# A change to a kernel

A Trainium2 kernel in raw Bass. Each change is traced through the code before it is run; then its result is given, and at the end why.

## The inputs

From the reference program:

~~~python
D_MODEL = 1024
BATCH = 1
SEQ = 512
DEPTH = 2
CHUNK = 64
Q_BLOCK = 128
N_BUCKETS = 32
MAX_DISTANCE = 128
EPS = 1e-6
A_HEADS = D_MODEL // 256
A_QK_DIM = 64
A_V_DIM = 2 * A_QK_DIM
A_WIDTH = A_HEADS * A_V_DIM
CONV_CH = D_MODEL // 2
CONV_WIDTH = 31
EVEN_IN = 3 * A_WIDTH + 2 * CONV_CH
GLA_HEADS = 4
GLA_KEY = D_MODEL // 2
GLA_VAL = D_MODEL
GLA_DK = GLA_KEY // GLA_HEADS
GLA_DV = GLA_VAL // GLA_HEADS
GATE_RANK = 16
GATE_TAU = 16.0
ODD_IN = 2 * GLA_KEY + 2 * GLA_VAL + GATE_RANK
PEER_HEADS = 8
N_KEYS = 128
N_EXPERTS = N_KEYS * N_KEYS
PEER_TOPK = 16
PEER_KEY_DIM = 256
PEER_HALF = PEER_KEY_DIM // 2
TOKEN_BLOCK = 128
kernel_name = "hybrid_diffattn_conformer_gla_peer"
_drawn_inputs = setup_inputs
def setup_inputs(seed: int = 0) -> dict:
    key = jax.random.key(seed)
    ks = iter(jax.random.split(key, 32))
    f32 = jnp.float32
    n_even = (DEPTH + 1) // 2
    n_odd = DEPTH // 2
    def nrm(shape, scale):
        return jax.random.normal(next(ks), shape, f32) * scale
    def gain(shape):
        return 1.0 + nrm(shape, 0.02)
    return {
        "x": nrm((BATCH, SEQ, D_MODEL), 1.0),
        "rel_bias": nrm((N_BUCKETS, A_HEADS), 0.1),
        "ln_mix": gain((DEPTH, D_MODEL)),
        "ln_ffn": gain((DEPTH, D_MODEL)),
        "even_w_in": nrm((n_even, D_MODEL, EVEN_IN), D_MODEL ** -0.5),
        "lam_q1": nrm((n_even, A_QK_DIM), 0.1),
        "lam_k1": nrm((n_even, A_QK_DIM), 0.1),
        "lam_q2": nrm((n_even, A_QK_DIM), 0.1),
        "lam_k2": nrm((n_even, A_QK_DIM), 0.1),
        "subln_g": gain((n_even, A_V_DIM)),
        "conv_w": nrm((n_even, CONV_WIDTH, CONV_CH), CONV_WIDTH ** -0.5),
        "conv_b": nrm((n_even, CONV_CH), 0.02),
        "conv_ln_g": gain((n_even, CONV_CH)),
        "conv_ln_b": nrm((n_even, CONV_CH), 0.02),
        "even_w_out": nrm((n_even, A_WIDTH + CONV_CH, D_MODEL), (A_WIDTH + CONV_CH) ** -0.5),
        "odd_w_in": nrm((n_odd, D_MODEL, ODD_IN), D_MODEL ** -0.5),
        "w_gate2": nrm((n_odd, GATE_RANK, GLA_KEY), GATE_RANK ** -0.5),
        "b_gate2": nrm((n_odd, GLA_KEY), 0.1),
        "gla_norm_g": gain((n_odd, GLA_DV)),
        "odd_w_out": nrm((n_odd, GLA_VAL, D_MODEL), GLA_VAL ** -0.5),
        "peer_w_query": nrm((DEPTH, D_MODEL, PEER_HEADS * PEER_KEY_DIM), D_MODEL ** -0.5),
        "peer_sub_keys": nrm((DEPTH, PEER_HEADS, 2, N_KEYS, PEER_HALF), PEER_HALF ** -0.5),
        "peer_u": nrm((DEPTH, N_EXPERTS, D_MODEL), D_MODEL ** -0.5),
        "peer_v": nrm((DEPTH, N_EXPERTS, D_MODEL), 0.25),
        "ln_final": gain((D_MODEL,)),
    }
def setup_inputs(seed=0):
    import zlib
    import numpy as np
    out = dict(_drawn_inputs(seed))
    spreads = {}
    factors = {'lam_q1': 63.302,
     'conv_ln_g': 2.825,
     'conv_ln_b': 3.035,
     'gla_norm_g': 14.551,
     'ln_final': 8.117,
     'ln_ffn': 3.034,
     'subln_g': 2.951}
    for name, (base, spread) in spreads.items():
        noise = np.random.default_rng([zlib.crc32(name.encode()), seed]).standard_normal(out[name].shape)
        drawn = base * np.exp(spread * noise) if base else spread * noise
        out[name] = __import__('jax').numpy.asarray(drawn.astype(out[name].dtype))
    for name, factor in factors.items():
        out[name] = (out[name] * factor).astype(out[name].dtype)
    return out
~~~

## The kernel

This version passes the check below. Parts that the changes do not touch are left out, as marked.

~~~python
import math
from contextlib import ExitStack
import numpy as np
import concourse.bass as bass
from concourse import mybir
F32 = mybir.dt.float32
BF16 = mybir.dt.bfloat16
U32 = mybir.dt.uint32
ALU = mybir.AluOpType
ACT = mybir.ActivationFunctionType
AX = mybir.AxisListType.X
P = 128
D = 1024
T = 512
KD = D // P
TT = T // P
EPS = 1e-6
HEADS = 4
DV = 128
QK = 64
CT = 4
# ... lines 22 to 24 left out
CHUNK = 64
# ... lines 26 to 28 left out
TAU = 16.0
PH = 8
TOPK = 16
NK = 128
REL = 640
TPG = 4
NG = NK // TPG
STREAM = 2 * NK
RING = 8
CHK = 32
GT = 1
TD = T - GT * P
DT = TT - GT
# ... lines 42 to 44 left out
NBUF = 5
NST = NCK - 2
# ... lines 47 to 53 stand in the diff
C_CONVW = C_SUBG + 1
C_CONVB = C_CONVW + CT * TAPS
C_LNG = C_CONVB + CT
C_LNB = C_LNG + CT
C_GLAG = C_LNB + CT
C_LAM = C_GLAG + 2
NCOL = C_LAM + 4
K_ID = 0
# ... lines 62 to 66 left out
A_RAW = 0
A_HI = 8192
A_LO = 12288
A_XS = 16384
# ... lines 71 to 76 left out
def build(nc, x_d, cols_d, const_d, hot_d, relb_d, wmix_d, wz_d, wg2_d, wq_d, u_d, ur0_d, ur1_d, v0_d, v1_d,
# ... lines 78 to 83 left out
    with ExitStack() as ctx:
        def sb(name, shape, dt=F32):
            return ctx.enter_context(nc.sbuf_tensor(name, shape, dt))
        def sem(name):
            return ctx.enter_context(nc.semaphore(name))
        x = sb("x_res", [P, TT, D])
        xnT = sb("xnT", [P, KD, T])
        xnh = sb("xnh", [P, KD, TD], BF16)
        xnl = sb("xnl", [P, KD, TD], BF16)
        cols = sb("cols", [P, NCOL])
# ... lines 94 to 96 left out
        epsc = sb("epsc", [P, 1])
# ... lines 98 to 100 left out
        ss = sb("ss", [P, TT])
        std = sb("std", [P, TT])
        rstd = sb("rstd", [P, TT])
# ... lines 104 to 115 left out
        ps = ctx.enter_context(nc.psum_tensor("ps", [P, 8, 512], F32))
# ... lines 117 to 128 left out
        ident = const[:, K_ID:K_ID + P]
        iota = const[:, K_IOTA:K_IOTA + P]
        ones = const[:, K_ONE:K_ONE + P]
        raw = [view(A_RAW + 4096 * s, TPG, D) for s in range(2)]
        rawf = [view(A_RAW + 4096 * s, TPG * D) for s in range(2)]
        wblk = [view(A_RAW + 4096 * s, KD, 512) for s in range(2)]
        hi = viewb(A_HI, RING, D)
        lo = viewb(A_LO, RING, D)
        xs = view(A_XS, TT, D)
# ... lines 138 to 148 left out
        m_cat = view(26752, KD, T)
        m_xs = view(26752, TT, D)
# ... lines 151 to 171 left out
        g_oT = view(32768, KD, T)
# ... lines 173 to 184 left out
        gbc = view(o + 4096, D)
# ... lines 186 to 209 left out
        chi = [viewb(at, TPG, TD) for at in c_at]
        clo = [viewb(at + TPG * TD // 2, TPG, TD) for at in c_at]
        f_g = view(0, D)
        f_y = view(4096, TT, D)
        consts_in = sem("consts_in")
        x_in = [sem(f"x_in{tt}") for tt in range(TT)]
        lnf_in = sem("lnf_in")
# ... lines 217 to 222 left out
        x_new = sem("x_new")
        prep = sem("prep")
        pool_prep = sem("pool_prep")
# ... lines 226 to 232 stand in the diff
        o_done = sem("o_done")
        o_free = sem("o_free")
        tr_done = sem("tr_done")
        tr_free = sem("tr_free")
# ... lines 237 to 246 left out
        conv_out = sem("conv_out")
# ... lines 248 to 261 left out
        kv_done = sem("kv_done")
        st_ready = sem("st_ready")
# ... lines 264 to 269 stand in the diff
        tile_used = sem("tile_used")
        gelu_done = sem("gelu_done")
# ... lines 272 to 290 left out
        clo_ready = sem("clo_ready")
        gbc_in = sem("gbc_in")
# ... lines 293 to 297 left out
        out_done = sem("out_done")
# ... lines 299 to 301 left out
        U0 = 20
        CONST_DMAS = 16 * 3
# ... lines 304 to 309 stand in the diff
            sp.dma_start(cols[:], cols_d).then_inc(consts_in, 16)
            sp.dma_start(relb[:], relb_d).then_inc(consts_in, 16)
            sp.dma_start(m_hot[0:32], hot_d).then_inc(hot_in, 16)
            for tt in range(TT):
                sp.dma_start(x[:, tt], x_d[tt * P:(tt + 1) * P]).then_inc(x_in[tt], 16)
            def block_load(b):
                if b >= 2:
                    sp.wait_ge(*used_at[b - 2])
                if b == Z_BLOCK:
                    sp.dma_start(wblk[b % 2][:, :, 0:RANK], wz_d).then_inc(w_in[b % 2], 16)
                else:
                    n = b if b < Z_BLOCK else b - 1
                    sp.dma_start(wblk[b % 2], wmix_d[n]).then_inc(w_in[b % 2], 16)
# ... lines 323 to 343 stand in the diff
                    sp.dma_start(grf[s], gate_d[g]).then_inc(gh_in[s], 16)
                for s in range(2):
                    sp.wait_ge(g_out[s], 16 * (NST // 2 * (L + 1) + 1))
                gates_load(NG - 2, 0)
                stream_load(v_d[L][:, NG - 2], NG, 0)
# ... lines 349 to 351 left out
                for s in range(2):
                    sp.wait_ge(h_out[s], 16 * ((NG // 2 - 1) * (L + 1) + 1))
                with sp.Fori(0, NG // 2 - 1) as i:
                    for s in range(2):
                        stream_load(v_d[L][:, i * 2 + s], i * 2 + (NG + 2 + s), s)
                        sp.wait_ge(clo_ready, i * 2 + (NG * L + s + 3))
# ... lines 358 to 387 left out
        def _(pool):
            pool.memset(m_up[:, :, 0:TAPS - 1], 0.0).then_inc(pool_prep, 1)
            def gather(L, g):
# ... lines 391 to 395 left out
                at = bass.IndirectOffsetOnAxis(ap=eidx[:, g % P:g % P + 1], axis=0)
                pool.indirect_dma_start(ring[n % NBUF], None, ur_d[L] if g < P else vr_d[L], at).then_inc(gat_in[n % NBUF], 16)
            for g in range(2 * P):
                gather(0, g)
            pool.wait_ge(tile_used, STREAM + RING)
# ... lines 401 to 405 left out
        def _(act):
# ... lines 407 to 409 left out
                act.dma_start(prime[s:s + 1], const_d[s:s + 1, 0:P]).then_inc(h_out[s], 16)
                act.dma_start(prime[2 + s:3 + s], const_d[s:s + 1, 0:P]).then_inc(g_out[s], 16)
# ... lines 412 to 431 stand in the diff
                unit[0] += 1
                act.wait_ge(p_done, j + 1)
# ... lines 434 to 443 stand in the diff
                            unit_out(m_up[:, 2 * n + c, TAPS - 1:])
# ... lines 445 to 449 left out
                def exps(u):
                    act.wait_ge(nm_ready, u + 1)
                    n = P * (u // HEADS + 1)
                    for s in range(2):
                        act.activation(m_e[u % 3][:, s, 0:n], m_e[u % 3][:, s, 0:n], ACT.Exp,
                                       bias=nmax[:, u, s:s + 1], accum_out=esum[:, u, s:s + 1]).then_inc(e_ready, 1)
# ... lines 456 to 461 left out
                def values_out(u):
# ... lines 463 to 467 left out
                    act.activation(m_junk, ps[:, 7 - 6 * (u % 2), 0:DV], ACT.Square,
                                   accum_out=hss[:, u:u + 1]).then_inc(ao_out, 1)
                exps(0)
                for u in range(16):
# ... lines 472 to 480 left out
                    if u == 8:
                        act.wait_ge(st_done, 2)
                        act.activation(m_std, ps[:, 0], ACT.Sqrt, bias=epsc[:], scale=1.0 / (CT * P)).then_inc(cstd_ready, 1)
                    if u == 11:
                        for ct in range(CT):
                            act.wait_ge(cn_ready, ct + 1)
                            act.activation(m_cat[:, CT + ct], m_y[:, ct], ACT.Silu, bias=cols[:, C_LNB + ct:C_LNB + ct + 1],
                                           scale=cols[:, C_LNG + ct:C_LNG + ct + 1]).then_inc(conv_out, 1)
                values_out(15)
                act.drain()
# ... lines 491 to 497 stand in the diff
                    unit[0] += 1
                    act.wait_ge(p_done, j + 1)
                    act.activation(g_rl[:, tt], ps[:, j % 2], ACT.Relu, scale=-1.0)
                    act.activation(g_ab[:, tt], ps[:, j % 2], ACT.Abs).then_inc(p_free, 1)
                act.drain()
                act.activation(g_ab, g_ab, ACT.Exp, scale=-1.0)
                act.drain()
                act.activation(g_ab, g_ab, ACT.Ln, bias=1.0).then_inc(lg_abs, 1)
# ... lines 506 to 512 left out
                act.activation(dcy[:].rearrange("p h c -> p (h c)"), ps[:, j % 2, 0:HEADS * NCH], ACT.Exp,
                               scale=-1.0 / TAU).then_inc(p_free, 1)
# ... lines 515 to 522 left out
                for tt in range(TT):
                    act.wait_ge(go_done, tt + 1)
                    for h in range(HEADS):
                        act.activation(g_junk, ps[:, 4 + 2 * (tt % 2) + h // 2, (h % 2) * DVG:(h % 2 + 1) * DVG],
# ... lines 527 to 532 stand in the diff
                act.wait_ge(tile_used, n + 1)
                act.activation(hi[:, s], raw[s // TPG][:, s % TPG], ACT.Copy).then_inc(hi_ready, 1)
# ... lines 535 to 543 stand in the diff
                    c = n // TPG
                    ahead(n + TPG)
                    if n % TPG == 0:
                        act.wait_ge(h_out[c % 2], 16 * ((NG // 2 - 1) * L + c // 2 + 1))
                    if between:
                        between(n // RING)
                    act.wait_ge(tile_used, T0 + n + 1 + RING)
                    act.activation(hst[c % 2][:, n % TPG], ps[:, n % 2, 0:TD], ACT.Gelu_apprx_tanh).then_inc(gelu_done, 1)
                def h_store(c):
                    act.wait_ge(gelu_done, NK * L + TPG * (c + 1) + 2)
                    act.dma_start(h_d[c], hsf[c % 2]).then_inc(h_out[c % 2], 16)
                def queries_out(h):
                    act.wait_ge(q_done, h + (PH * L + 1))
# ... lines 557 to 563 left out
                def gates_out(b):
                    c, at = b // 4, 2 + 2 * (b % 2)
# ... lines 566 to 574 left out
                def high(k):
                    s = k % 2
                    act.wait_ge(cf_ready, NG * L + k + 1)
                    act.wait_ge(tile_used, T0 + NK + TPG * (k + 1))
                    act.activation(chi[s].rearrange("p a b -> p (a b)"), hst[s].rearrange("p a b -> p (a b)"),
                                   ACT.Copy).then_inc(chi_ready, 1)
                for n in range(NK):
# ... lines 582 to 584 left out
                    if n >= TPG and n % TPG == 1 and n // TPG - 1 < NG - 2:
                        h_store(n // TPG - 1)
                    if n == NK // 2 + 3:
                        act.wait_ge(pick_tr, 3 * L + 1)
                        act.activation(pk[:, 0], ps[:, 6, 0:TD], ACT.Copy)
                        act.wait_ge(pick_tr, 3 * L + 2)
# ... lines 591 to 597 stand in the diff
                        high(k)
                    if k + 1 < NG:
                        for q in range(TPG):
                            ahead(NK + TPG * (k + 1) + q)
                    if k == HG_GROUP:
                        act.wait_ge(hg_ready, L + 1)
                        act.activation(hg, hg, ACT.Gelu_apprx_tanh).then_inc(hg_act, 1)
            mixer0()
# ... lines 606 to 612 stand in the diff
            dve.sem_inc(clo_ready, 2)
            dve.wait_ge(consts_in, CONST_DMAS)
            dve.memset(zeros[:], 0.0)
            dve.memset(epsc[:], EPS)
            dve.tensor_copy(iota_2[:], iota.unsqueeze(2).to_broadcast([P, P, 2]))
            dve.tensor_scalar(subg[:], cols[:, C_SUBG:C_SUBG + 1], 1.0 - LAM_INIT, None, ALU.mult)
            dve.tensor_tensor(lamp[:, 0:1], cols[0:QK, C_LAM:C_LAM + 1], cols[0:QK, C_LAM + 1:C_LAM + 2], ALU.mult)
            dve.tensor_tensor(lamp[:, 1:2], cols[0:QK, C_LAM + 2:C_LAM + 3], cols[0:QK, C_LAM + 3:C_LAM + 4], ALU.mult)
# ... lines 621 to 649 stand in the diff
                        dve.wait_ge(p_free, 4 * (ct // 2) + ct % 2 + 3)
                        u = m_up[:, ct, TAPS - 1:]
                        dve.tensor_tensor(u, u, m_sig[:, ct], ALU.mult)
                    for j in range(TAPS):
                        dve.drain()
                        for ct in pair:
# ... lines 656 to 688 left out
                for u in range(16):
# ... lines 690 to 703 left out
                    if u == 10:
                        for ct in range(CT):
                            dve.tensor_tensor(m_y[:, ct], m_y[:, ct], m_rs, ALU.mult).then_inc(cn_ready, 1)
# ... lines 707 to 709 left out
                for u in range(16):
                    a = m_ao[:, u // HEADS, (u % HEADS) * DV:(u % HEADS + 1) * DV]
                    dve.tensor_scalar(a, a, hrstd[:, u:u + 1], None, ALU.mult).then_inc(heads_ready, 1)
                for h in range(HEADS):
                    dve.wait_ge(tr_done, h + 1)
# ... lines 715 to 721 stand in the diff
                    dve.wait_ge(p_free, U0 + 1 + TT + HEADS + TT + 1 + tt + 1)
                    dve.tensor_tensor(g_k[:, tt], g_k[:, tt], g_dec[:, tt], ALU.mult).then_inc(kdec_ready, 1)
                for c in range(NCH):
                    for h in range(HEADS):
# ... lines 726 to 730 left out
                        else:
                            dve.wait_ge(st_ready, HEADS * (c - 1) + h + 1)
                            dve.scalar_tensor_tensor(g_st[:, c, h], g_st[:, c - 1, h], dcy[:, h, c:c + 1], kv,
                                                     ALU.mult, ALU.add).then_inc(st_ready, 1)
                for tt in range(TT):
                    dve.wait_ge(go_ss, HEADS * (tt + 1))
                    dve.wait_ge(p_free, U0 + 1 + TT + HEADS + TT + 1 + TT + 2 * TT + 2 * TT)
                    for b in range(2):
                        g = g_g[:, tt, b * 512:(b + 1) * 512]
                        dve.tensor_tensor(g, g, ps[:, 4 + 2 * (tt % 2) + b], ALU.mult).then_inc(go_out, 1)
# ... lines 741 to 743 left out
                for tt in range(TT):
                    for h in range(HEADS):
                        g = g_g[:, tt, h * DVG:(h + 1) * DVG]
                        dve.tensor_scalar(g, g, hrstd[:, tt * HEADS + h:tt * HEADS + h + 1], None,
                                          ALU.mult).then_inc(heads_ready, 1)
                for kd in range(KD):
                    dve.wait_ge(tr_done, HEADS + kd + 1)
# ... lines 751 to 756 stand in the diff
                dve.wait_ge(hi_ready, n + 1)
# ... lines 758 to 771 stand in the diff
                dve.tensor_tensor(xg, xg, gbc, ALU.mult)
# ... lines 773 to 779 left out
                def dots(count):
                    for _ in range(count):
                        if taken[0] < P:
                            row, g = taken_in()
                            dve.tensor_tensor_reduce(row, row, xg, 1.0, 0.0, ALU.mult, ALU.add,
                                                     hg[:, g:g + 1]).then_inc(gat_free, 1)
                            if taken[0] == P:
                                dve.drain().then_inc(hg_ready, 1)
# ... lines 788 to 793 left out
                for h in range(PH):
# ... lines 795 to 815 left out
                    for first, rows, width in ((0, 4, TOPK), (4, TOPK - 4, 4)):
                        a = val[:, :, 0, first:first + rows].unsqueeze(3).to_broadcast([P, TT, rows, width])
                        b = val[:, :, 1, 0:width].unsqueeze(2).to_broadcast([P, TT, rows, width])
                        at = 0 if first == 0 else 80
# ... lines 820 to 866 left out
                    at = slice(h * TOPK, (h + 1) * TOPK)
# ... lines 868 to 903 left out
                def scale(k):
                    s, g = k % 2, (k + NG - 2) % NG
                    if k < 2:
                        dve.wait_ge(gelu_done, NK * L + TPG * (g + 1) + 2)
                    dve.wait_ge(gh_in[s], (32 * (NG // 2) - 16) * L + 16 + 32 * (k // 2))
                    h4 = hst[s].rearrange("p q (c t) -> p q c t", t=CHK)
                    early = h4[:, :, 0:NST]
                    dve.tensor_tensor(early, early, gr[s].rearrange("p c q t -> p q c t"), ALU.mult)
                    dve.wait_ge(g_read, NB * (L + 1) + 2)
                    for c in range(2):
                        late = h4[:, :, NST + c]
                        dve.tensor_tensor(late, late, gst[c][:, g].rearrange("p (q t) -> p q t", q=TPG), ALU.mult)
                    dve.drain().then_inc(cf_ready, 1)
                def low(k):
                    dve.wait_ge(chi_ready, NG * L + k + 1)
                    dve.tensor_tensor(clo[k % 2], hst[k % 2], chi[k % 2], ALU.subtract).then_inc(clo_ready, 1)
                for n in range(NK // 2 + 3, NK):
# ... lines 921 to 942 stand in the diff
                        dots(V_DOTS - 1)
                    else:
                        if k == HG_GROUP:
                            dve.wait_ge(hg_act, L + 1)
                            dve.tensor_tensor(cf, hg, gt[:, 0], ALU.mult)
# ... lines 948 to 950 left out
                dve.drain().then_inc(x_new, 1)
                for tt in range(GT, TT):
# ... lines 953 to 969 stand in the diff
            pe.sem_inc(s_done, 1)
# ... lines 971 to 986 stand in the diff
                j = unit[0]
# ... lines 988 to 991 left out
            def by_columns(b, c, cols_of=P):
                arrived(b)
                bank = unit_bank()
                at = slice(c * P, c * P + cols_of)
                for kd in range(KD):
                    last = pe.matmul(bank[0:cols_of], wblk[b % 2][:, kd, at], xnT[:, kd], start=kd == 0, stop=kd == KD - 1)
                last.then_inc(p_done, 1)
            def by_tokens(b, tt):
                arrived(b)
                bank = unit_bank()
                at = slice(tt * P, (tt + 1) * P)
# ... lines 1003 to 1025 stand in the diff
                pe.wait_ge(hot_in, 16)
                for h in range(HEADS):
                    if h >= 2:
                        pe.wait_ge(tab_ready, h - 1)
# ... lines 1030 to 1036 stand in the diff
                for tt in range(TT):
                    by_tokens(4, tt)
                pe.wait_ge(p_free, U0)
                def logits(u):
# ... lines 1041 to 1044 left out
                    for s in range(2):
                        at = slice(s * QK, (s + 1) * QK)
# ... lines 1047 to 1073 left out
                for u in range(16):
# ... lines 1075 to 1079 left out
                    if u == 2:
                        pe.wait_ge(sq_ready, CT)
                        for ct in range(CT):
# ... lines 1083 to 1096 stand in the diff
                        if h >= 2 and tt == 0:
# ... lines 1098 to 1107 stand in the diff
                pe.wait_ge(p_free, unit[0])
                pe.wait_ge(wg2_in, 16)
# ... lines 1110 to 1131 left out
                for c in range(NCH):
                    at = slice((c % 2) * CHUNK, (c % 2 + 1) * CHUNK)
# ... lines 1134 to 1142 left out
                for tt in range(TT):
# ... lines 1144 to 1146 left out
                    for h in range(HEADS):
                        for c in range(2):
                            at = slice(c * CHUNK, (c + 1) * CHUNK)
# ... lines 1150 to 1153 left out
                for kd in range(KD):
                    for tt in range(TT):
                        pe.wait_ge(heads_ready, 16 + HEADS * tt + kd // 2 + 1)
                        if kd >= 2 and tt == 0:
# ... lines 1158 to 1168 stand in the diff
                    pe.wait_ge(lo_ready, n + 1)
                    pe.wait_ge(gelu_done, first + (NK * L + j + 1))
                    j %= RING
                    for kd in range(KD):
                        uh = hi[:, j, kd * P:(kd + 1) * P]
# ... lines 1174 to 1177 left out
                    last.then_inc(tile_used, 1)
                with pe.Fori(0, PH) as h:
                    tile(h * RING, 0)
                    pe.wait_ge(wq_in, h * 16 + 16 * (PH * L + 1))
                    for s in range(2):
                        at = slice(s * P, (s + 1) * P)
# ... lines 1184 to 1188 left out
                    for tt in range(TT):
                        for s in range(2):
                            at = (tt * 2 + s) % 4
# ... lines 1192 to 1209 left out
                def batch(first, b):
# ... lines 1211 to 1214 left out
                    for t in range(BT):
                        g = ps[:, 2 + 2 * (b % 2) + t // 4, (t % 4) * P:(t % 4 + 1) * P]
                        first, high, low = [k[:, t // 2, :, t % 2] for k in hot]
# ... lines 1218 to 1220 left out
                with pe.Fori(0, NB // RING) as i:
                    for j in range(RING):
                        tile(i * RING, B0 + j)
                        batch(i * RING, j)
                for j in range(RING):
                    tile(0, NK - RING + j)
# ... lines 1227 to 1255 stand in the diff
            peer(1)
def kernel(**inputs):
# ... lines 1258 to 1269 left out
    cols = np.concatenate([
# ... lines 1271 to 1311 left out
~~~

## The check

Each version is built for the chip and then run in the instruction-level simulator with its race detector on. The run must end, and the outputs must be finite and agree with the reference within bounds. A version can fail by a data race, a semaphore race, a deadlock, NaN or inf, wrong values, a read of memory that it has not written, or a refusal by the build. The simulator fills memory that was never written with NaN and refuses most reads of bytes that still belong to an earlier tile.

## Change 1, to the kernel above

~~~diff
--- before.py
+++ after.py
@@ -47,7 +47,7 @@
 B0 = NK // 2 + 8
 HEAD_DOTS = 9
 V_DOTS = 5
-HG_GROUP = 5
+HG_GROUP = 6
 CAND = 128
 C_GAIN = 0
 C_SUBG = C_GAIN + 4 * KD
@@ -226,7 +226,8 @@
         norm_std = sem("norm_std")
         xs_ready = sem("xs_ready")
         xt_done = sem("xt_done")
-        xt_out = sem("xt_out")
+        xt_low = sem("xt_low")
+        xt_high = sem("xt_high")
         xn_split = sem("xn_split")
         p_done = sem("p_done")
         p_free = sem("p_free")
@@ -264,6 +265,7 @@
         go_done = sem("go_done")
         go_ss = sem("go_ss")
         go_out = sem("go_out")
+        first_in = [sem(f"first_in{q}") for q in range(TPG)]
         raw_in = [sem(f"raw_in{s}") for s in range(2)]
         hi_ready = sem("hi_ready")
         lo_ready = sem("lo_ready")
@@ -304,6 +306,8 @@
         ends = [4, 8, 12, 16, U0, None, None] + [U0 + n for n in (1, 9, 18, 22, 26, 30, 34)]
         used_at = [(p_done, n) for n in ends] + [(o_done, 12), (o_done, 16)]
         used_at[5:7] = [(o_done, 4), (o_done, 8)]
+        def turn_bank(k, tt):
+            return 2 * tt if k == 2 else 2 + 2 * (tt % 3)
         @block.sync
         def _(sp):
             sp.dma_start(const[:], const_d).then_inc(consts_in, 16)
@@ -323,21 +327,23 @@
             def peer_loads(L):
                 T0, G0 = STREAM * L, 2 * NG * L
                 sp.wait_ge(o_done, 8 * (L + 1))
-                for s in range(2):
-                    sp.dma_start(rawf[s], u_d[L, s]).then_inc(raw_in[s], 16)
-                sp.dma_start(gbc, gffn_d[L]).then_inc(gbc_in, 16)
+                for q in range(TPG):
+                    sp.dma_start(raw[0][:, q], u_d[L, 0][:, q * D:(q + 1) * D]).then_inc(first_in[q], 16)
+                sp.dma_start(rawf[1], u_d[L, 1]).then_inc(raw_in[1], 16)
                 def head_load(h):
                     sp.wait_ge(s_done, h + (PH * L + 1))
                     sp.dma_start(qk_w, wq_d[L, h]).then_inc(wq_in, 16)
+                head_load(0)
+                sp.dma_start(gbc, gffn_d[L]).then_inc(gbc_in, 16)
                 def stream_load(src, g, s):
                     sp.wait_ge(hi_ready, T0 + TPG * (g - 1))
                     sp.wait_ge(lo_ready, T0 + TPG * (g - 1))
                     sp.dma_start(rawf[s], src).then_inc(raw_in[s], 16)
-                with sp.Fori(0, PH) as h:
-                    head_load(h)
-                    for s in range(2):
-                        stream_load(u_d[L, h * 2 + (2 + s)], h * 2 + (2 + s), s)
-                with sp.Fori(PH, 2 * PH - 1) as h:
+                with sp.Fori(0, PH - 1) as h:
+                    stream_load(u_d[L, h * 2 + 2], h * 2 + 2, 0)
+                    head_load(h + 1)
+                    stream_load(u_d[L, h * 2 + 3], h * 2 + 3, 1)
+                with sp.Fori(PH - 1, 2 * PH - 1) as h:
                     for s in range(2):
                         stream_load(u_d[L, h * 2 + (2 + s)], h * 2 + (2 + s), s)
                 def gates_load(g, s):
@@ -412,20 +418,26 @@
             for s in range(2):
                 act.wait_ge(h_out[s], 16)
                 act.wait_ge(g_out[s], 16)
+            def norm_tile(k, tt):
+                if k == 0:
+                    act.wait_ge(x_in[tt], 16)
+                else:
+                    act.wait_ge(x_new, TT * (k - 1) + tt + 1)
+                act.activation((m_xs if k == 0 else xs)[:, tt], x[:, tt], ACT.Square, accum_out=ss[:, tt:tt + 1])
+                act.drain()
+                act.activation(std[:, tt:tt + 1], ss[:, tt:tt + 1], ACT.Sqrt, bias=epsc[:], scale=1.0 / D).then_inc(norm_std, 1)
+            def norm_low(k, tt):
+                act.wait_ge(xt_done, 2 * (TT * k + tt) + 1)
+                for kd in range(KD // 2):
+                    last = act.activation(xnT[:, kd, tt * P:(tt + 1) * P], ps[:, turn_bank(k, tt), kd * P:(kd + 1) * P], ACT.Copy,
+                                          scale=cols[:, C_GAIN + KD * k + kd:C_GAIN + KD * k + kd + 1])
+                last.then_inc(xt_low, 1)
             def norm(k):
                 for tt in range(TT):
-                    if k == 0:
-                        act.wait_ge(x_in[tt], 16)
-                    else:
-                        act.wait_ge(x_new, TT * (k - 1) + tt + 1)
-                    act.activation((m_xs if k == 0 else xs)[:, tt], x[:, tt], ACT.Square, accum_out=ss[:, tt:tt + 1])
-                act.drain()
-                act.activation(std[:], ss[:], ACT.Sqrt, bias=epsc[:], scale=1.0 / D).then_inc(norm_std, 1)
-            def norm_out(k):
-                for kd in range(KD):
-                    act.wait_ge(xt_done, KD * k + kd + 1)
-                    act.activation(xnT[:, kd], ps[:, kd % 2], ACT.Copy,
-                                   scale=cols[:, C_GAIN + KD * k + kd:C_GAIN + KD * k + kd + 1]).then_inc(xt_out, 1)
+                    norm_tile(k, tt)
+                    if tt:
+                        norm_low(k, tt - 1)
+                norm_low(k, TT - 1)
             unit = [0]
             def unit_out(dst, func=ACT.Copy, scale=1.0, rows=P):
                 j = unit[0]
@@ -434,10 +446,9 @@
                 act.activation(dst, ps[0:rows, j % 2], func, scale=scale).then_inc(p_free, 1)
             def mixer0():
                 act.wait_ge(prep, 1)
-                norm(0)
                 act.wait_ge(setup_mm, 1)
                 act.activation(lame[:], ps[:, 7, 0:2], ACT.Exp).then_inc(setup_ev, 1)
-                norm_out(0)
+                norm(0)
                 for n in range(2):
                     for c in range(4):
                         if c < 2:
@@ -491,7 +502,6 @@
                 act.activation(hstd[:], hss[:], ACT.Sqrt, bias=epsc[:], scale=1.0 / DV).then_inc(hstd_ready, 1)
             def mixer1():
                 norm(2)
-                norm_out(2)
                 unit_out(g_z[0:RANK], rows=RANK)
                 for tt in range(TT):
                     j = unit[0]
@@ -527,6 +537,8 @@
                                        ACT.Square, accum_out=hss[:, tt * HEADS + h:tt * HEADS + h + 1]).then_inc(go_ss, 1)
                         act.drain()
                 act.activation(hstd[:], hss[:], ACT.Sqrt, bias=epsc[:], scale=1.0 / DVG).then_inc(hstd_ready, 1)
+            def arrival(L, n):
+                return 16 * (16 * 2 * L + n // RING + 1 - (L + 1) * (n % RING == 0))
             def split_hi(n, s, first):
                 if first is not None:
                     act.wait_ge(raw_in[s // TPG], first)
@@ -535,9 +547,10 @@
             def peer(L):
                 T0, G0 = STREAM * L, 2 * NG * L
                 norm(2 * L + 1)
-                norm_out(2 * L + 1)
                 def ahead(n):
-                    split_hi(T0 + n, n % RING, 8 * G0 + 16 * (n // RING + 1) if n % TPG == 0 else None)
+                    if n < TPG:
+                        act.wait_ge(first_in[n], 16 * (L + 1))
+                    split_hi(T0 + n, n % RING, arrival(L, n) if n >= TPG and n % TPG == 0 else None)
                 for n in range(TPG):
                     ahead(n)
                 def tile(n, between=None):
@@ -591,7 +604,7 @@
                         act.activation(pk[:, 1], ps[:, 5, 0:TD], ACT.Copy).then_inc(pick_i, 1)
                         act.wait_ge(ge_sub, L + 1)
                         act.activation(ex, ex, ACT.Exp).then_inc(ge_exp, 1)
-                    if n == NK - 2:
+                    if n == NK - 3:
                         high(0)
                 for k in range(NG):
                     if k:
@@ -606,7 +619,8 @@
             peer(0)
             mixer1()
             peer(1)
-            norm(4)
+            for tt in range(TT):
+                norm_tile(4, tt)
         @block.vector
         def _(dve):
             dve.sem_inc(topk_done, 1)
@@ -621,29 +635,51 @@
             for h in range(HEADS):
                 last = dve.tensor_scalar(m_rbb[0:32, h], ones[0:32], relb[:, h:h + 1], None, ALU.mult)
             last.then_inc(prep, 1)
-            def norm(k):
-                dve.wait_ge(norm_std, k + 1)
-                dve.reciprocal(rstd[:], std[:])
+            def norm_tile(k, tt):
+                dve.wait_ge(norm_std, TT * k + tt + 1)
+                dve.reciprocal(rstd[:, tt:tt + 1], std[:, tt:tt + 1])
                 dve.drain()
-                for tt in range(TT):
-                    dve.tensor_scalar((m_xs if k == 0 else xs)[:, tt], x[:, tt], rstd[:, tt:tt + 1], None, ALU.mult).then_inc(xs_ready, 1)
+                dve.tensor_scalar((m_xs if k == 0 else xs)[:, tt], x[:, tt], rstd[:, tt:tt + 1], None, ALU.mult).then_inc(xs_ready, 1)
+            def norm_high(k, tt):
+                dve.wait_ge(xt_done, 2 * (TT * k + tt) + 2)
+                for kd in range(KD // 2, KD):
+                    at = (kd - KD // 2) * P
+                    last = dve.tensor_scalar(xnT[:, kd, tt * P:(tt + 1) * P], ps[:, turn_bank(k, tt) + 1, at:at + P],
+                                             cols[:, C_GAIN + KD * k + kd:C_GAIN + KD * k + kd + 1], None, ALU.mult)
+                last.then_inc(xt_high, 1)
+            def norm_split(k, tt):
+                norm_high(k, tt)
+                if tt >= GT:
+                    dve.wait_ge(xt_low, TT * k + tt + 1)
+                    src, at = xnT[:, :, tt * P:(tt + 1) * P], slice((tt - GT) * P, (tt - GT + 1) * P)
+                    dve.drain()
+                    dve.tensor_copy(xnh[:, :, at], src)
+                    dve.drain()
+                    dve.tensor_tensor(xnl[:, :, at], src, xnh[:, :, at], ALU.subtract).then_inc(xn_split, 1)
             outs = [0]
             def project_out(m):
-                for dh in range(2):
-                    for tt in range(TT):
+                for tt in range(TT):
+                    for dh in range(2):
                         j = outs[0]
                         outs[0] += 1
                         dve.wait_ge(o_done, j + 1)
                         xp = x[:, tt, dh * 512:(dh + 1) * 512]
                         dve.tensor_tensor(xp, xp, ps[:, j % 2], ALU.add).then_inc(o_free, 1)
-                        if dh == 1:
-                            dve.drain().then_inc(x_new, 1)
+                    dve.drain().then_inc(x_new, 1)
+                    norm_tile(2 * m + 1, tt)
+                    if tt:
+                        norm_split(2 * m + 1, tt - 1)
+                norm_split(2 * m + 1, TT - 1)
             def mixer0():
                 for h in range(HEADS):
                     dve.wait_ge(setup_mm, 2 + h)
                     dve.tensor_copy(m_tab[:, h], ps[:, 2 + 2 * (h % 2):4 + 2 * (h % 2)].rearrange(
                         "p a b -> p (a b)")[:, 0:REL]).then_inc(tab_ready, 1)
-                norm(0)
+                for tt in range(TT):
+                    norm_tile(0, tt)
+                    if tt:
+                        norm_high(0, tt - 1)
+                norm_high(0, TT - 1)
                 dve.wait_ge(pool_prep, 1)
                 for pair in ((0, 1), (2, 3)):
                     for ct in pair:
@@ -715,7 +751,6 @@
                     dve.tensor_scalar(m_cat[:, h], ps[:, 2 + h % 2], subg[:, 0:1], None, ALU.mult).then_inc(tr_free, 1)
                 project_out(0)
             def mixer1():
-                norm(2)
                 dve.wait_ge(lg_abs, 1)
                 dve.tensor_tensor(g_nla, g_rl, g_ab, ALU.add).then_inc(nla_ready, 1)
                 for tt in range(TT):
@@ -751,6 +786,8 @@
                     dve.tensor_scalar(g_oT[:, kd], ps[:, 2 + kd % 2], cols[:, C_GLAG + kd % 2:C_GLAG + kd % 2 + 1], None,
                                       ALU.mult).then_inc(tr_free, 1)
                 project_out(1)
+            def arrival(L, n):
+                return 16 * (16 * 2 * L + n // RING + 1 - (L + 1) * (n % RING == 0))
             def split_lo(n, s, first):
                 if first is not None:
                     dve.wait_ge(raw_in[s // TPG], first)
@@ -758,14 +795,10 @@
                 dve.tensor_tensor(lo[:, s], raw[s // TPG][:, s % TPG], hi[:, s], ALU.subtract).then_inc(lo_ready, 1)
             def peer(L):
                 T0, G0 = STREAM * L, 2 * NG * L
-                norm(2 * L + 1)
-                for kd in range(KD):
-                    dve.wait_ge(xt_out, KD * (2 * L + 1) + kd + 1)
-                    dve.tensor_copy(xnh[:, kd], xnT[:, kd, GT * P:T])
-                    dve.drain()
-                    dve.tensor_tensor(xnl[:, kd], xnT[:, kd, GT * P:T], xnh[:, kd], ALU.subtract).then_inc(xn_split, 1)
                 def ahead(n):
-                    split_lo(T0 + n, n % RING, 8 * G0 + 16 * (n // RING + 1) if n % TPG == 0 else None)
+                    if n < TPG:
+                        dve.wait_ge(first_in[n], 16 * (L + 1))
+                    split_lo(T0 + n, n % RING, arrival(L, n) if n >= TPG and n % TPG == 0 else None)
                 for n in range(TPG):
                     ahead(n)
                 dve.wait_ge(gbc_in, 16 * (L + 1))
@@ -921,22 +954,28 @@
                     if B0 <= n < B0 + NB:
                         hots(n - B0)
                     ahead(n + TPG)
-                    if n == NK - 3:
+                    if n == NK - 4:
                         scale(0)
+                    if n == NK - 2:
+                        low(0)
                     if B0 <= n < B0 + NB:
                         dots(1 if n % 3 else 0)
-                    elif n >= B0:
+                    elif B0 <= n < NK - 2:
                         dots(2)
-                low(0)
+                for q in range(TPG):
+                    ahead(NK + TPG + q)
+                scale(1)
+                dots(1)
+                low(1)
                 for k in range(NG):
-                    if k:
+                    if k > 1:
                         scale(k)
                         if k > HG_GROUP:
                             sums(1)
                         else:
                             dots(1)
                         low(k)
-                    if k + 1 < NG:
+                    if 0 < k < NG - 1:
                         for q in range(TPG):
                             ahead(NK + TPG * (k + 1) + q)
                     if k < HG_GROUP:
@@ -953,17 +992,28 @@
                     dve.wait_ge(out_done, DT * L + tt)
                     xp = x[:, tt].rearrange("p (a b) -> p a b", a=2)
                     dve.tensor_tensor(xp, xp, ps[:, 2 * tt:2 * tt + 2], ALU.add).then_inc(x_new, 1)
+                    dve.drain()
+                    closing(L, tt - 1)
+                closing(L, TT - 1)
+            def closing(L, tt):
+                if L == 0:
+                    norm_tile(2, tt)
+                    if tt:
+                        norm_high(2, tt - 1)
+                    if tt == TT - 1:
+                        norm_high(2, tt)
+                else:
+                    dve.wait_ge(norm_std, 4 * TT + tt + 1)
+                    dve.reciprocal(rstd[:, tt:tt + 1], std[:, tt:tt + 1])
+                    if tt == 0:
+                        dve.wait_ge(lnf_in, 16)
+                    dve.drain()
+                    dve.scalar_tensor_tensor(f_y[:, tt], x[:, tt], rstd[:, tt:tt + 1], f_g, ALU.mult,
+                                             ALU.mult).then_inc(xs_ready, 1)
             mixer0()
             peer(0)
             mixer1()
             peer(1)
-            dve.wait_ge(norm_std, 5)
-            dve.reciprocal(rstd[:], std[:])
-            dve.wait_ge(lnf_in, 16)
-            dve.drain()
-            for tt in range(TT):
-                dve.scalar_tensor_tensor(f_y[:, tt], x[:, tt], rstd[:, tt:tt + 1], f_g, ALU.mult,
-                                         ALU.mult).then_inc(xs_ready, 1)
         @block.tensor
         def _(pe):
             pe.sem_inc(tile_used, RING)
@@ -971,16 +1021,20 @@
             pe.sem_inc(g_built, 2)
             unit = [0]
             outs = [0]
-            def norm(k):
+            def turned(k, tt):
+                if k != 2 and tt == 3:
+                    pe.wait_ge(xt_low, TT * k + 1)
+                    pe.wait_ge(xt_high, TT * k + 1)
+                pe.wait_ge(xs_ready, TT * k + tt + 1)
                 for kd in range(KD):
-                    if kd >= 2:
-                        pe.wait_ge(xt_out, KD * k + kd - 1)
-                    for tt in range(TT):
-                        if kd == 0:
-                            pe.wait_ge(xs_ready, TT * k + tt + 1)
-                        last = pe.transpose(ps[:, kd % 2, tt * P:(tt + 1) * P], (m_xs if k == 0 else xs)[:, tt, kd * P:(kd + 1) * P], ident)
-                    last.then_inc(xt_done, 1)
-                pe.wait_ge(xt_out, KD * (k + 1))
+                    at = kd % (KD // 2) * P
+                    last = pe.transpose(ps[:, turn_bank(k, tt) + kd // (KD // 2), at:at + P],
+                                        (m_xs if k == 0 else xs)[:, tt, kd * P:(kd + 1) * P], ident)
+                    if kd % (KD // 2) == KD // 2 - 1:
+                        last.then_inc(xt_done, 1)
+            def all_turned(k):
+                pe.wait_ge(xt_low, TT * (k + 1))
+                pe.wait_ge(xt_high, TT * (k + 1))
             def arrived(b):
                 pe.wait_ge(w_in[b % 2], 16 * (b // 2 + 1))
             def unit_bank():
@@ -1003,23 +1057,28 @@
                 for kd in range(KD):
                     last = pe.matmul(bank, xnT[:, kd, at], wblk[b % 2][:, kd], start=kd == 0, stop=kd == KD - 1)
                 last.then_inc(p_done, 1)
-            def project_out(b0, src, order, begun=0):
+            def project_out(m, b0, src, order, begun=0):
                 for dh in range(2):
-                    b = b0 + dh
-                    arrived(b)
-                    for tt in range(TT):
+                    arrived(b0 + dh)
+                for tt in range(TT):
+                    for dh in range(2):
+                        b = b0 + dh
                         j = outs[0]
                         outs[0] += 1
                         if j >= 2:
                             pe.wait_ge(o_free, j - 1)
                         at = slice(tt * P, (tt + 1) * P)
                         for n, (kd, done, count) in enumerate(order):
-                            if dh == 0 and tt < 2 and n < begun:
+                            if tt == 0 and n < begun:
                                 continue
-                            if dh == 0 and tt == 0:
+                            if tt == 0 and dh == 0:
                                 pe.wait_ge(done, count)
                             last = pe.matmul(ps[:, j % 2], src[:, kd, at], wblk[b % 2][:, kd], start=n == 0, stop=n == KD - 1)
                         last.then_inc(o_done, 1)
+                    if tt:
+                        turned(2 * m + 1, tt - 1)
+                turned(2 * m + 1, TT - 1)
+                all_turned(2 * m + 1)
             def mixer0():
                 pe.wait_ge(prep, 1)
                 pe.matmul(ps[:, 7, 0:2], ones[0:QK], lamp[:], start=True, stop=True).then_inc(setup_mm, 1)
@@ -1030,7 +1089,9 @@
                     pe.matmul(ps[:, 2 + 2 * (h % 2)], m_rbb[0:32, h], m_hot[0:32, 0:512], start=True, stop=True)
                     pe.matmul(ps[:, 3 + 2 * (h % 2), 0:REL - 512], m_rbb[0:32, h], m_hot[0:32, 512:REL],
                               start=True, stop=True).then_inc(setup_mm, 1)
-                norm(0)
+                for tt in range(TT):
+                    turned(0, tt)
+                all_turned(0)
                 for b in range(4):
                     for c in range(4):
                         by_columns(b, c)
@@ -1083,14 +1144,14 @@
                             last = pe.matmul(ps[:, 0], ones, m_sq[:, ct], start=ct == 0, stop=ct == CT - 1)
                         last.then_inc(st_done, 1)
                 values(15)
-                arrived(5)
-                for tt in range(2):
-                    if tt == 1:
+                for dh in range(2):
+                    arrived(5 + dh)
+                    if dh == 1:
                         pe.wait_ge(ao_out, 16)
                     for ct in range(CT):
-                        if tt == 0:
+                        if dh == 0:
                             pe.wait_ge(conv_out, ct + 1)
-                        pe.matmul(ps[:, tt], m_cat[:, CT + ct, tt * P:(tt + 1) * P], wblk[1][:, CT + ct], start=ct == 0, stop=False)
+                        pe.matmul(ps[:, dh], m_cat[:, CT + ct, 0:P], wblk[(5 + dh) % 2][:, CT + ct], start=ct == 0, stop=False)
                 for h in range(HEADS):
                     for tt in range(TT):
                         pe.wait_ge(heads_ready, HEADS * tt + h + 1)
@@ -1098,10 +1159,9 @@
                             pe.wait_ge(tr_free, h - 1)
                         last = pe.transpose(ps[:, 2 + h % 2, tt * P:(tt + 1) * P], m_ao[:, tt, h * DV:(h + 1) * DV], ident)
                     last.then_inc(tr_done, 1)
-                project_out(5, m_cat, [(CT + ct, conv_out, ct + 1) for ct in range(CT)]
+                project_out(0, 5, m_cat, [(CT + ct, conv_out, ct + 1) for ct in range(CT)]
                             + [(h, tr_free, h + 1) for h in range(HEADS)], begun=CT)
             def mixer1():
-                norm(2)
                 b = Z_BLOCK
                 pe.wait_ge(pool_prep, 2)
                 by_columns(b, 0, RANK)
@@ -1158,11 +1218,10 @@
                             pe.wait_ge(tr_free, HEADS + kd - 1)
                         last = pe.transpose(ps[:, 2 + kd % 2, tt * P:(tt + 1) * P], g_g[:, tt, kd * P:(kd + 1) * P], ident)
                     last.then_inc(tr_done, 1)
-                project_out(b + 1, g_oT, [(kd, tr_free, HEADS + kd + 1) for kd in range(KD)])
+                project_out(1, b + 1, g_oT, [(kd, tr_free, HEADS + kd + 1) for kd in range(KD)])
             def peer(L):
                 T0 = STREAM * L
-                norm(2 * L + 1)
-                pe.wait_ge(xn_split, KD * (L + 1))
+                pe.wait_ge(xn_split, DT * (L + 1))
                 def tile(first, j):
                     n = first + (T0 + j)
                     pe.wait_ge(hi_ready, n + 1)
@@ -1227,29 +1286,46 @@
                 pe.wait_ge(g_read, NB * (L + 1) + 2)
                 for b in range(2, 8):
                     pe.matmul(ps[:, b], zeros[:, 0:P], zeros[:], start=True, stop=False)
-                def group(i, s, end):
+                def products(s, q, tt, stop):
+                    ch = chi[s][:, q, tt * P:(tt + 1) * P]
+                    cl = clo[s][:, q, tt * P:(tt + 1) * P]
+                    for c, v in ((ch, hi), (ch, lo), (cl, hi)):
+                        for dh in range(2):
+                            last = pe.matmul(ps[:, 2 + 2 * tt + dh], c, v[:, TPG * s + q, dh * 512:(dh + 1) * 512],
+                                             start=False, stop=stop and c is cl)
+                    return last
+                def group(i, s):
                     pe.wait_ge(clo_ready, i * 2 + (NG * L + s + 3))
                     for q in range(TPG):
-                        slot = TPG * s + q
-                        n = i * RING + (T0 + NK + slot)
+                        n = i * RING + (T0 + NK + TPG * s + q)
                         pe.wait_ge(hi_ready, n + 1)
                         pe.wait_ge(lo_ready, n + 1)
                         for tt in range(DT):
-                            ch = chi[s][:, q, tt * P:(tt + 1) * P]
-                            cl = clo[s][:, q, tt * P:(tt + 1) * P]
-                            for c, v in ((ch, hi), (ch, lo), (cl, hi)):
-                                for dh in range(2):
-                                    last = pe.matmul(ps[:, 2 + 2 * tt + dh], c, v[:, slot, dh * 512:(dh + 1) * 512],
-                                                     start=False, stop=end and q == TPG - 1 and c is cl)
-                            if end and q == TPG - 1 and tt < DT - 1:
-                                last.then_inc(out_done, 1)
+                            last = products(s, q, tt, False)
                         last.then_inc(tile_used, 1)
+                def last_group():
+                    pe.wait_ge(clo_ready, NG * (L + 1) + 2)
+                    pe.wait_ge(hi_ready, T0 + STREAM)
+                    pe.wait_ge(lo_ready, T0 + STREAM)
+                    for tt in range(DT):
+                        for q in range(TPG):
+                            last = products(1, q, tt, q == TPG - 1)
+                            if tt == DT - 1:
+                                last.then_inc(tile_used, 1)
+                        if tt < DT - 1:
+                            pe.drain().then_inc(out_done, 1)
+                        if tt == 1 and L == 0:
+                            turned(2, 0)
+                    pe.drain().then_inc(out_done, 1)
+                    if L == 0:
+                        for tt in range(GT, TT):
+                            turned(2, tt)
+                        all_turned(2)
                 with pe.Fori(0, NG // 2 - 1) as i:
                     for s in range(2):
-                        group(i, s, False)
-                group(NG // 2 - 1, 0, False)
-                group(NG // 2 - 1, 1, True)
-                pe.drain().then_inc(out_done, 1)
+                        group(i, s)
+                group(NG // 2 - 1, 0)
+                last_group()
             mixer0()
             peer(0)
             mixer1()
~~~

### Trace

1. Hunks in order.
 - `HG_GROUP` 5→6.
 - Semaphore `xt_out` becomes `xt_low` and `xt_high`; `first_in[0..3]` is new.
 - `turn_bank(k, tt)`: 2*tt for k==2, else 2+2*(tt%3).
 - SP: the first group goes as four row DMAs on `first_in`, `head_load(0)` is hoisted, and stream loads interleave with head loads.
 - ACT: norm per token tile, `norm_low` evacuating kd 0..3; exp of `lame` before `norm(0)`; `ahead` waits on `first_in` and `arrival`; `high(0)` at NK-3; final `norm_tile(4, tt)`.
 - DVE: `norm_tile`, `norm_high`, `norm_split`; `project_out` tt-major; peer tail moved (`scale(0)` NK-4, `low(0)` NK-2, `scale(1)`/`low(1)` before the k loop); `closing`.
 - PE: `turned`, `all_turned`, tt-major `project_out` needing two weight blocks, `begun` on tt 0, `last_group` ordered by tt.

2. Raw load counts. Per layer, `raw_in[0]` formerly received 32 loads (64 groups over two slots: 32 u groups and 32 v groups). Now slot 0 loses one per layer. `arrival(L, n)` = 16*(32L + n//8 + 1 - (L+1)*(n%8==0)). L=0, n=4: slot 1, 16, its first load. n=8: slot 0, 16*(2-1)=16, its first load. L=1, n=8: 16*(32+2-2)=512; slot 0 has 31 from layer 0, plus one, =32 loads, 512. Slot 1, L=1, n=4: 16*33, correct. If n were a loop variable, `n % RING == 0` would be a problem; is it? Inside `tile` and `ahead`, n is a Python integer for `range(NK)` loops. Counts close.

3. `first_in[n]` wait is 16*(L+1), one DMA each per layer: exact. The source `u_d[L, 0][:, q*D:(q+1)*D]` has shape [P, D], as `rawf[1]` receives [P, TPG*D]. Legal.

4. SP order. `stream_load(.., g, s)` waits `hi_ready >= T0+4(g-1)`. For g=2 it needs 4 splits, the tiles of group 0. Trip h=0: load g=2, then `head_load(1)` waits `s_done >= 1+8L+1`, with the initial `sem_inc(s_done, 1)`; that is head 0 scored on PE. Then g=3. Could PE's head 0 need g=3? PE tile(h*RING, 0) and on for head 0 use tiles 0..7, groups 0 and 1, loaded first. ACT/DVE `ahead(n+TPG)` for n=4..7 touches tiles 8..11, group 2, loaded ahead of `head_load(1)`. Does PE's head 0 tail wait on tile n+8 beyond? The tiles per head number 8 at most, since `Fori(0, PH)` steps h*RING. Group 3 (tiles 12..15) is split by `ahead` at n=8..11, in head 1. Does DVE top-k for head 0 block behind? It holds the same order as the splits. Closed. Trips: first loop h=0..6 loads g=2..15 and heads 1..7; second h=7..14 loads g=16..31. `hi_ready` for the last load is unchanged. Total u groups 2+30=32. `gbc` comes after `head_load(0)`, which waits s_done 8L+1: at L=0 met by the preset; at L=1 by head 7 of layer 0.

5. Is `gbc_in` late harmful? DVE waits it after four `ahead`s; SP waits only for s_done already reached. Closed. Whether `qk_w` at `head_load(0)` overlaps mixer memory depends on omitted layout, but before the change it was loaded after the same `o_done` wait and the same s_done wait. But the `o_done` count 8(L+1) now means all projections are done either way. The raw, hi, `gbc` writes come after that same point. However `xs` at A_XS and the mixer's `m_cat` at 26752.. matter: `norm_tile(1, 0)` now runs while `project_out(0)` still reads `m_cat` and `wblk` on PE.

6. Regions under overlapped norm. `xs` occupies view offsets 16384..20479 (TT*D = 4096 fp32). `wblk[s]` is A_RAW+4096s, ending at 8192. `m_cat` is 26752..30847; `g_oT` 32768..36863. No overlap with `xs`. The ACT write `xs[:, 0]` of Square waits `x_new >= 1`, that is after o_done 2. Does `xs` overlap other mixer buffers still live, such as `m_ao` or `m_tab`? Live at that time are `m_cat`, `wblk`, `x`; `m_ao`'s last reads are the transposes counted by `tr_done`, waited by DVE before its first project step. Closed.

 `xnT` is written by `norm_low(1, 0)` during projection; projection reads `src` only. `xnh`/`xnl` are rewritten at L=1 while earlier readers are the peer(0) PE tiles, long past. Closed.

7. PSUM banks in k=1,3. Projection uses banks 0 and 1; turns use 2..7: tt=0 banks 2,3; tt=1 4,5; tt=2 6,7; tt=3 2,3, guarded by `xt_low`/`xt_high >= TT*k+1`. Before, banks 2,3 held `tr_done` transposes, read by DVE `tr_free`; PE waits all `tr_free` counts in the order list at tt=0, dh=0. For mixer0, `begun=CT` skips n<4 but waits the four `tr_free`. Banks 4..7: `values` use 7-6*(u%2), banks 7 and 1; the wait `ao_out 16` covers both. For mixer1 go banks 4..7 are read by ACT and DVE before `heads_ready`. Closed.

 For the pre-accumulation, dh=1 targets bank 1 after `ao_out 16` (u=15 uses bank 1); dh=0 targets bank 0, whose statistics were read before `conv_out`. As before. Each bank's start clears only its own bank.

8. Weight blocks: `project_out` needs b0 and b0+1 resident together, slots 1 and 0. Block 6 loads when `used_at[4]` = (p_done, U0) is met, and block 5 when `used_at[3]` = (p_done, 16). Both happen before attention. Block 7 is the Z block (ends list: indices 5,6 None, then U0+1), waiting `used_at[5]` = (o_done, 4). With the new order o_done 4 means tt 0 and 1 with both dh; block 5 is still read by tt 2 and 3 (o_done 5 and 7).

 Does SP load block 7 right then? `block_load(7)` would write `wblk[1]` at o_done>=4, while PE matmuls of j=4 and 6 read `wblk[1]`. Where are mixer1's loads issued? `peer_loads(0)` begins with o_done 8 and fills `raw`, the same bytes as `wblk`; the second mixer's blocks must follow peer loads, since peer uses that raw memory between. So loads for block 7 come after peer 0's streams, past o_done 8. If they were issued earlier, `rawf[0]`/`rawf[1]` would overwrite the weights. The lines after `peer_loads` are left out, but the memory sharing fixes the order. Mixer1's out blocks: last two indices 14,15 have no later `block_load`, and `(o_done, 12)`, `(o_done, 16)` entries serve nothing printed but peer loads wait 16. Closed.

 Does block 15 arrive before o_done of block 14? It waits `used_at[13]` = U0+34, a p_done count. No cycle.

9. ACT/DVE interlock in `project_out`. DVE: add j=0,1, x_new, `norm_tile` waits norm_std 4k+1; ACT gives it after x_new. PE: tt=1's matmuls need o_free 1 and 2, then `turned(1,0)` waits xs_ready. DVE then adds tt=1 (o_done 3,4 precede turned(0) on PE), `norm_tile(1)`, `norm_split(0)` waits xt_done. ACT: `norm_tile(1)` waits x_new for tt=1, then `norm_low(0)`. No cycle. xt_done: two increments per tile, 2(4k+tt)+1 for the low bank, +2 for the high; PE completes in order.

 DVE and ACT read different banks (b+1 and b). Bank 2 refill at tt=3 waits both. `xs[:, tt]` is read by PE, with xs_ready. Closed.

10. Norm 0. `turned(0,0)` writes banks 2,3 while tables used 2..5 and bank 7. DVE reads all tables before `norm_tile(0,0)`, so xs_ready covers them. Bank 7 at tt=2 (6,7) holds the `lame` input: ACT exp now precedes `norm(0)`, so norm_std → xs_ready orders it. ACT waits setup_mm 1, PE gives it after prep; no cycle. `m_xs` aliases `m_cat`, written later by units. `m_up` written before the x transposes end? PE `all_turned(0)` precedes units. Closed.

11. Peer tail. `scale(0)` at n=NK-4 waits `gelu_done >= NK*L+4*(30+1)+2` = 126 for g=30 (tiles 120..123): at DVE n=124 ACT must have done tile 123. Preset of 2 implied. DVE's `ahead` through n=124 gives tile 128; fine. It also waits `g_read NB+2`, from hots up to B0+NB. B0=72, NB is left out; `Fori(0, NB//RING)` followed by one 8-tile run gives NB=48, hots end at 119. Closed. `high(0)` at ACT n=125 needs cf_ready from DVE n=124, and `tile_used >= T0+128+4`; with preset 8 that is 124 tiles read by PE. Tile 124's PE needs only `lo_ready` and gelu. `low(0)` at DVE n=126 waits chi_ready 1, from ACT n=125; ACT needs `ahead(129)`'s hi wait on raw and slot only. Slot 1 (tile 129) is freed by tile_used. Closed.

 `scale(1)`: g = 31, tiles 124..127, `gelu_done 130`, all ACT tiles; ACT's 126, 127 need PE tiles 126, 127, whose lo was split earlier. DVE `ahead(132..135)` before it needs hi from ACT: ACT gives 132..135 in its loop k=0, after n=127 and `ahead` for k+1. The condition `if k: high(k)` is skipped at k=0. Closed. `low(1)` needs `high(1)`, ACT k=1, after cf_ready 2 and tile_used of group 0, whose PE needs clo_ready 3. DVE gave that at n=126.

12. k loop: for k=0, no scale, then `k < HG_GROUP`: dots; k=1: `ahead(NK+8..11)`. k=30: 252..255; k=31 none. Total 128+4+124. `cf_ready` order equals low order.

 Dots count: formerly n>=120 gave 8 tiles×2=16; now n=120..125 gives 12, plus `dots(1)`, minus `dots(1)` at k=1 (moved), plus one more group of HG: k=5 adds 1+V_DOTS-1 =5. Net: -4+5=+1, so still at least P.

 The sums: from k≥HG_GROUP the count of groups falls by one; `sums` is in omitted lines.

13. `last_group`: waits clo_ready NG(L+1)+2. Old end: i=15, s=1: 30+32L+1+3=32L+34. Equal. tile_used: four increments at tt=2. ACT's `high(k)` waits in later groups are none. `out_done` 3 per layer: DVE waits DT*L+tt. `turned(2,0)` after tt==1 writes banks 0,1, used last by tiles 126,127, read by ACT gelu, whose chain closed through chi. It waits xs_ready 9, from x tile 0, `x_new` first inc. DVE `closing(0, 0)` runs in tt=1's trip after out_done 1. DVE's tt=1 add precedes closing 0; PE emitted out_done 1 and 2 before. `turned(2,1)` writes banks 2,3, read by DVE add tt=1 before xs_ready for 1. tt=3: banks 6,7, likewise. `xs` (16384..) overlap with `hst`, `ring` or `gbc` remains a layout matter: is anything in `xs` still live when ACT squares tile 0 during `last_group`?

14. That write comes at `x_new` 5, before PE's last products read `chi[1]`/`clo[1]` for tt=1,2. Formerly ACT's tile 0 also started at the first `x_new`, whose `dve.drain().then_inc(x_new, 1)` line is unchanged and does not wait out_done, so Square already wrote `xs[:,0]` alongside these matmuls; `xs` tile 1 likewise after out_done 1. For L=1 `f_y` at 4096..8191 is raw slot 1 and `f_g` raw slot 0: hi and lo splits are done. Writes to `f_y[:,0]` follow DVE's last lo split; ACT's raw reads finished before hi_ready, which lo waits. `f_g` and `lnf_in` loading is unchanged in the diff. ACT's `xs` in norm 4 is as before.

15. k=2 on ACT: norm(2) `norm_low` writes `xnT` tile 0 while peer PE's products read chi/clo and hi/lo, not `xnT`; query matmuls ended. DVE `norm_high(2, ...)` runs in closing. x_new for k=2: 4+tt+1, tt=0 from drain, others per add. The increment sits on the add, then ACT reads. Counts are one per tile. `closing(L, tt-1)` with GT=1 calls 0,1,2 then 3: all once. For L=0 tt=3 does high 2, high 3. ACT Square of tile tt reads x after `x_new`, and DVE's next read of that tile waits norm_std: fine. `ss`/`std` columns: the reuse is ordered through norm_std. ACT's next `ss` write for k+1 follows x_new, which follows DVE's earlier read of std.

16. Same-engine hazards: `norm_split` puts a drain between DVE's high half and `xnh`, after xt_low. The drain stands after the wait. `closing` is preceded by a drain after the add; `norm_tile` has a drain after reciprocal. ACT drains between accum_out and Sqrt. xn_split total DT=3 per layer, PE waits 3(L+1). Closed.

17. No fault was established. The riskiest accesses are `turned(2, 0)` into banks 0,1 and the o_done 4 reload, closed by the gelu/clo_ready chain and by `sp.wait_ge(o_done, 8 * (L + 1))`. Residual risk sits in omitted layout and `sums`. The forecast is a pass.

Verdict before the run: it passes the check (chance of passing: 75 in 100).

### Result

The version passed the check.

## Why change 1 passed

A near version failed with a semaphore race:

~~~text
SemaphoreRace: Activation (I-2817) waits for semaphore $158 first_in >= 16, which can be met by SP (I-77) (incremented it to 16) and also by SP (I-80) (incremented it to 64): on hardware the wait may pass after either.
~~~

From that version to this one:

~~~diff
--- before.py
+++ after.py
@@ -266,5 +266,5 @@
         go_ss = sem("go_ss")
         go_out = sem("go_out")
-        first_in = sem("first_in")
+        first_in = [sem(f"first_in{q}") for q in range(TPG)]
         raw_in = [sem(f"raw_in{s}") for s in range(2)]
         hi_ready = sem("hi_ready")
@@ -329,5 +329,5 @@
                 sp.wait_ge(o_done, 8 * (L + 1))
                 for q in range(TPG):
-                    sp.dma_start(raw[0][:, q], u_d[L, 0][:, q * D:(q + 1) * D]).then_inc(first_in, 16)
+                    sp.dma_start(raw[0][:, q], u_d[L, 0][:, q * D:(q + 1) * D]).then_inc(first_in[q], 16)
                 sp.dma_start(rawf[1], u_d[L, 1]).then_inc(raw_in[1], 16)
                 def head_load(h):
@@ -550,5 +550,5 @@
                 def ahead(n):
                     if n < TPG:
-                        act.wait_ge(first_in, 16 * (TPG * L + n + 1))
+                        act.wait_ge(first_in[n], 16 * (L + 1))
                     split_hi(T0 + n, n % RING, arrival(L, n) if n >= TPG and n % TPG == 0 else None)
                 for n in range(TPG):
@@ -798,5 +798,5 @@
                 def ahead(n):
                     if n < TPG:
-                        dve.wait_ge(first_in, 16 * (TPG * L + n + 1))
+                        dve.wait_ge(first_in[n], 16 * (L + 1))
                     split_lo(T0 + n, n % RING, arrival(L, n) if n >= TPG and n % TPG == 0 else None)
                 for n in range(TPG):
~~~

The place most likely to break was the first weight group, now loaded as four row DMAs. `ahead(n)` waits for row n alone, so the wait must identify one DMA. This version does that: each transfer ends `.then_inc(first_in[q], 16)`, and both ACT and DVE wait `first_in[n], 16 * (L + 1)`. Each semaphore gets one DMA per layer. Layer 1's comes only after `sp.wait_ge(o_done, 8 * (L + 1))`, so no second DMA can stand in for the first.

In the near version all four rows incremented a single `first_in`, and the wait was `16 * (TPG * L + n + 1)`. Four increments reach 16, 32, 48 and 64. The message says the Activation wait for 16 can be met by SP's I-77 and also by I-80, whose increment reached 64. These are likely the row-0 and row-3 loads.

The deciding rule is in the message and on the Trainium skill's DMA page: DMAs from one issuing engine do not complete in FIFO order, and engine completions of two DMAs sharing a semaphore can fill each other's count. So 16 need not mean that row 0 has landed. The page records stale reads on trn2 from such sharing. The near version was not run on a chip.

The trace in hindsight. Right. Step 3 decided it with "one DMA each per layer: exact", but never asked what one shared semaphore would allow.

False steps:
- Step 10, "written later by units": the printed writes of `m_cat` are ACT's Silu at `u == 11` and DVE's `tensor_scalar` beside `tr_free`, not the projection units; the order still holds.
- Step 11, "`tile_used` of group 0": `high(1)` waits T0+136; less the preset 8 that is 128 tiles, so no V tile.
- Step 11, "needs only `lo_ready` and gelu": `tile` also waits `hi_ready`.
- Step 11, "hi wait on raw": 129 is not a multiple of 4, so `ahead(129)` has no raw wait.
- Step 12, "k=5 adds 1+V_DOTS-1 =5": k=5 adds 4 and k=6 adds 1; the net +1 stands.

Steps 6, 8, 12 and 13 leaned on left-out lines (layout, mixer-1 load order, `sums`); the pass settles these in the simulator.

To carry over. When one DMA is split so that consumers can start on its pieces, check that every other increment of the semaphore a wait names is ordered after the wait or after the increments it counts: for DMAs in flight together, cumulative counts on a shared semaphore do not tell which DMA landed, even when one engine issued them in order.
